# A change to a kernel

A Trainium2 kernel in Tile for eight cores. Each change is traced through the code before it is run; then its result is given, and at the end why.

## The inputs

From the reference program:

~~~python
D_MODEL = 1024
BATCH = 1
SEQ = 1024
DEPTH = 1
CHUNK = 128
SG_HEADS = 8
SG_WIDTH = D_MODEL
SG_HEAD_DIM = SG_WIDTH // SG_HEADS
CV_WIDTH = D_MODEL
CV_K = 31
FFN_DIM = 2816
FFN_K = 3
EPS = 1e-6
IN_COLS = 2 * SG_WIDTH + 2 * CV_WIDTH + 2 * D_MODEL
kernel_name = "hybrid_gmlp_conformer_convffn_encoder"
_drawn_inputs = setup_float32
def setup_float32(seed: int = 0) -> dict:
    key = jax.random.key(0)
    ks = jax.random.split(key, 20)
    f32 = jnp.float32
    L, D = DEPTH, D_MODEL
    def nrm(k, shape, scale):
        return jax.random.normal(k, shape, f32) * scale
    return {
        "x": jax.random.normal(ks[0], (BATCH, SEQ, D), f32),
        "norm1_g": 1.0 + nrm(ks[1], (L, D), 0.02),
        "w_in": nrm(ks[2], (L, D, IN_COLS), D ** -0.5),
        "sg_ln_g": 1.0 + nrm(ks[3], (L, SG_WIDTH), 0.02),
        "sg_ln_b": nrm(ks[4], (L, SG_WIDTH), 0.02),
        "sg_w": nrm(ks[5], (L, SG_HEADS, CHUNK, CHUNK), CHUNK ** -0.5),
        "sg_b": 1.0 + nrm(ks[6], (L, SG_HEADS, CHUNK), 0.1),
        "w_a_out": nrm(ks[7], (L, SG_WIDTH, D), SG_WIDTH ** -0.5),
        "cv_dw_w": nrm(ks[8], (L, CV_K, CV_WIDTH), CV_K ** -0.5),
        "cv_dw_b": nrm(ks[9], (L, CV_WIDTH), 0.02),
        "cv_ln_g": 1.0 + nrm(ks[10], (L, CV_WIDTH), 0.02),
        "cv_ln_b": nrm(ks[11], (L, CV_WIDTH), 0.02),
        "w_b_out": nrm(ks[12], (L, CV_WIDTH, D), CV_WIDTH ** -0.5),
        "w_o": nrm(ks[13], (L, D, D), D ** -0.5),
        "norm2_g": 1.0 + nrm(ks[14], (L, D), 0.02),
        "w_up": nrm(ks[15], (L, D, 2 * FFN_DIM), D ** -0.5),
        "ffn_dw_w": nrm(ks[16], (L, FFN_K, FFN_DIM), FFN_K ** -0.5),
        "ffn_dw_b": nrm(ks[17], (L, FFN_DIM), 0.02),
        "w_down": nrm(ks[18], (L, FFN_DIM, D), FFN_DIM ** -0.5),
        "final_g": 1.0 + nrm(ks[19], (D,), 0.02),
    }
def setup_float32(seed=0):
    import zlib
    import numpy as np
    out = dict(_drawn_inputs(seed))
    spreads = {}
    factors = {'norm1_g': 3.482,
     'sg_ln_g': 8.0,
     'sg_ln_b': 8.0,
     'cv_dw_b': 18.937,
     'cv_ln_g': 62.352,
     'cv_ln_b': 64.0,
     'norm2_g': 12.288,
     'ffn_dw_b': 16.894,
     'final_g': 8.047,
     'sg_b': 3.819}
    for name, (base, spread) in spreads.items():
        noise = np.random.default_rng([zlib.crc32(name.encode()), seed]).standard_normal(out[name].shape)
        drawn = base * np.exp(spread * noise) if base else spread * noise
        out[name] = __import__('jax').numpy.asarray(drawn.astype(out[name].dtype))
    for name, factor in factors.items():
        out[name] = (out[name] * factor).astype(out[name].dtype)
    return out
def setup_inputs():
    return {k: jnp.asarray(v).astype(jnp.bfloat16) for k, v in setup_float32(0).items()}
~~~

## The kernel

This version passes the check below. Lines that stand in the diff are not repeated here, as marked.

~~~python
from contextlib import ExitStack
import concourse.bass as bass
import concourse.tile as tile
from concourse import mybir
from concourse.masks import make_identity
from concourse.replica_groups import get_cc_xor_peer_info
BF = mybir.dt.bfloat16
F32 = mybir.dt.float32
ACT = mybir.ActivationFunctionType
OP = mybir.AluOpType
ALL = ("core_a", "core_b", "hbm")
GROUPS = [list(range(8))]
P = 128
EPS = 1e-6
MB = [128, 128, 96]
def input_shard_spec():
    return {
        "cv_dw_w": (None, None, ALL),
        "cv_dw_b": (None, ALL),
# ... lines 20 to 25 stand in the diff
    out = outs[0]
    V, A, G, PE, SP = nc.vector, nc.scalar, nc.gpsimd, nc.tensor, nc.sync
    pid = SP.partition_id()
    with ExitStack() as ctx:
        sb = ctx.enter_context(tc.sbuf_pool(name="sb", bufs=1))
        ov = ctx.enter_context(tc.sbuf_pool(name="ov", bufs=1))
        rot = ctx.enter_context(tc.sbuf_pool(name="rot", bufs=2))
        ps = ctx.enter_context(tc.psum_pool(name="ps", bufs=6))
        pst = ctx.enter_context(tc.psum_pool(name="pst", bufs=2))
        ET = mybir.EngineType
        ctx.enter_context(tc.manual_schedule(engines={ET.PE, ET.Activation, ET.DVE, ET.SP, ET.Pool}))
        def after(dma, ins):
            tc.add_manual_dep(
                dma.ins,
                ins.ins.name,
                mybir.DependencyInfo(mybir.DependencyClass.Sync, mybir.DependencyReason.DATA),
                reason="pace",
            )
        def T(shape, dt, name):
            return sb.tile(list(shape), dt, name=name)
        def O(shape, dt, name, kb):
            return ov.tile(list(shape), dt, name=name, offset=int(kb * 1024))
        def MM(shape=(P, 512)):
            return ps.tile(list(shape), F32, tag="mm", name="mm")
        def TP():
            return pst.tile([P, 4, P], BF, tag="tp", name="tp")
        nrecv = T([P, 8, 1024], BF, "nrecv")
        uvrecv = T([P, 8, 256], BF, "uvrecv")
        grecv = T([P, 8, 256], BF, "grecv")
# ... lines 55 to 64 stand in the diff
        g1 = T([P, 8], BF, "g1")
        SP.dma_start(out=g1[:], in_=ins["norm1_g"][0].rearrange("(k p) -> p k", p=P))
        win_ag = O([P, 8, 2, P], BF, "win_ag", 0)
        win_uv = O([P, 8, 256], BF, "win_uv", 4)
        win_gg = O([P, 8, 256], BF, "win_gg", 8)
        def wslice(c0, n, k0, k1):
            return w_in[0, k0 * P : k1 * P, bass.ds(pid * n + c0, n)].rearrange("(k p) c -> p k c", p=P)
        for k0 in (0, 4):
            for gi, c0 in ((1, 3072), (0, 2048)):
                SP.dma_start(out=win_ag[:, k0 : k0 + 4, gi, :], in_=wslice(c0, 128, k0, k0 + 4))
        taps = T([32, P], BF, "taps")
        G.memset(taps[:], 0.0)
        SP.dma_start(out=taps[0:31, :], in_=ins["cv_dw_w"][0])
        cvb = T([P, 1], BF, "cvb")
        SP.dma_start(out=cvb[:], in_=ins["cv_dw_b"].rearrange("o c -> c o"))
        warm = T([P, 512], BF, "warm")
        V.memset(warm[:], 0.0)
        wact = T([P, 1], F32, "wact")
        V.memset(wact[:], 0.0)
        A.activation(wact[:], wact[:], ACT.Gelu_apprx_tanh)
        ident = T([P, P], BF, "ident")
        make_identity(nc, ident[:])
        mhalf = T([P, 1], F32, "mhalf")
        G.memset(mhalf[:], -0.5)
        ones = T([P, P], BF, "ones")
        G.memset(ones[:], 1.0)
        identf = T([P, P], F32, "identf")
        V.tensor_copy(identf[:], ident[:])
        onesf = T([P, P], F32, "onesf")
        G.memset(onesf[:], 1.0)
        hT = O([P, 1056], BF, "hT", 26.5)
        G.memset(hT[:, 0:15], 0.0)
        G.memset(hT[:, 1039:1056], 0.0)
        def warmup(n):
            pm = MM()
# ... lines 100 to 106 stand in the diff
                s = sems.pop()
                n = cc.remote_dma_broadcast_einops(dst, src, remote_sem=s, **kw)
                cc.wait_inc(s, n, acquire=[dst])
            def a2a(dst, src):
                send(dst, src, rearrange="R p S f -> S p R f")
            def ag(dst, src):
                send(dst, src, repeat="R p f -> S p R f")
            def rstd(ssq, n):
                t = rot.tile([P, 1], F32, name="rs_t")
                if n == 2:
                    G.tensor_scalar(t[:], ssq[:, 0:1], ssq[:, 1:2], EPS, OP.add, OP.add)
                else:
                    G.tensor_scalar(t[:], ssq[:, 0:1], EPS, None, OP.add)
                r = rot.tile([P, 1], F32, name="rs_r")
                G.tensor_tensor(r[:], t[:], mhalf[:], OP.pow)
                return r
            def sumsq(src, dst):
                junk = rot.tile([P, 512], BF, name="junk")
                A.activation(junk[:], src, ACT.Square, scale=1.0 / 32, accum_out=dst)
            nsend = T([P, 8, P], BF, "nsend")
            nfl = nsend[:].rearrange("p a b -> p (a b)")
            def transposes(src, h):
                tp = TP()
                for k in range(4):
                    PE.transpose(tp[:, k, :], src[:, (h * 4 + k) * P : (h * 4 + k + 1) * P], ident[:])
                return tp
            def send_T(src, g, k0, k1):
                tp = TP()
                for k in range(k0, k1):
                    PE.transpose(tp[:, k - k0, :], src[:, k * P : (k + 1) * P], ident[:])
                e = V.tensor_tensor(
                    nsend[:, k0:k1, :],
                    tp[:, 0 : k1 - k0, :],
                    g[:, k0:k1].unsqueeze(2).to_broadcast([P, k1 - k0, P]),
                    OP.mult,
                )
                sl = slice(k0 * P, k1 * P)
                ag(nrecv[:, :, sl], nfl[:, sl])
                return e
            def send_row(r, dst):
                pr = pst.tile([1, P], F32, tag="tp", name="pr")
                PE.matmul(pr[:], r[:], identf[:], start=True, stop=True)
                rs = rot.tile([1, 2, P], BF, name="rs_row")
                V.tensor_copy(rs[:, 0, :], pr[:])
                e = V.tensor_tensor(rs[:, 1, :], pr[:], rs[:, 0, :], OP.subtract)
                ag(dst[:].rearrange("o r a t -> o r (a t)"), rs[:].rearrange("o a t -> o (a t)"))
                return e
            Rb = T([P, 1024], F32, "Rb")
            def bcast_row(row):
                for t in range(2):
                    pr = pst.tile([P, 512], F32, tag="tp", name="prb")
                    for a in range(2):
                        m = PE.matmul(
                            pr[:].rearrange("p (r t) -> p r t", r=4),
                            ones[0:1, :],
                            row[:, t * 4 : (t + 1) * 4, a, :],
                            start=(a == 0),
                            stop=(a == 1),
                        )
                    A.copy(Rb[:, t * 512 : (t + 1) * 512], pr[:])
                return m
            nr = nrecv[:].rearrange("p r (k t) -> p r k t", k=8)
            warmup(10)
            ss1 = T([P, 2], F32, "ss1")
            sumsq(xo[:, 0:512], ss1[:, 0:1])
            junkv = rot.tile([P, 512], BF, name="junk")
            V.scalar_tensor_tensor(
                junkv[:], xo[:, 512:1024], 1.0 / 1024, xo[:, 512:1024], OP.mult, OP.mult, accum_out=ss1[:, 1:2]
            )
            r1 = rstd(ss1, 2)
            nn = T([P, 1024], BF, "nn")
            V.tensor_scalar(nn[:, 0:512], xo[:, 0:512], r1[:], None, OP.mult)
            A.activation(nn[:, 512:1024], xo[:, 512:1024], ACT.Copy, scale=r1[:])
            for p in PIECES:
                send_T(nn, g1, *p)
            wsc = MM((P, 4, 8))
            for b in range(4):
                for j in range(4):
                    PE.matmul(
                        wsc[32 * j : 32 * j + 32, b, :],
                        taps[:, 32 * b : 32 * b + 32],
                        ident[0:32, 8 * j : 8 * j + 8],
                        start=True,
                        stop=True,
                        tile_position=(0, 32 * j),
                    )
            e4 = T([P, 32], BF, "e4")
            for j in range(4):
                G.tensor_copy(e4[32 * j : 32 * j + 32, :], ident[32 * j : 32 * j + 32, 32 * j : 32 * j + 32])
            cw = T([P, 32, 32], BF, "cw")
            V.scalar_tensor_tensor(
                cw[:],
                e4[:].unsqueeze(1).to_broadcast([P, 32, 32]),
                0.5,
                wsc[:].rearrange("p b i -> p (b i)").unsqueeze(2).to_broadcast([P, 32, 32]),
                OP.mult,
                OP.mult,
            )
            warmup(1)
            agmm = []
            acc = {(gi, t): MM() for t in range(2) for gi in (1, 0)}
            for k in range(8):
                for (gi, t), pm in acc.items():
                    m = PE.matmul(
                        pm[:].rearrange("p (r t) -> p r t", r=4),
                        win_ag[:, k, gi, :],
                        nr[:, t * 4 : (t + 1) * 4, k, :],
                        start=(k == 0),
                        stop=(k == 7),
                    )
                    agmm.append(m)
            for k0 in (0, 4):
                d = SP.dma_start(out=win_uv[:, k0 : k0 + 4, :], in_=wslice(0, 256, k0, k0 + 4))
                if k0 == 0:
                    after(d, agmm[4])
            for k0 in (0, 4):
                d = SP.dma_start(out=win_gg[:, k0 : k0 + 4, :], in_=wslice(4096, 256, k0, k0 + 4))
            sgw = O([P, 8, P], BF, "sgw", 20.5)
            SP.dma_start(out=sgw[:], in_=ins["sg_w"][0].rearrange("h i j -> i h j"))
            sgb = T([P, 8], BF, "sgb")
            SP.dma_start(out=sgb[:], in_=ins["sg_b"][0].rearrange("h i -> i h"))
            gB, bB = O([P, 1024], BF, "gB", 22.5), O([P, 1024], BF, "bB", 24.5)
            SP.dma_start(out=gB[:], in_=ins["sg_ln_g"].broadcast_to([P, 1024]))
            SP.dma_start(out=bB[:], in_=ins["sg_ln_b"].broadcast_to([P, 1024]))
            cg, cb, g2 = (T([P, 8], BF, n) for n in ("cg", "cb", "g2"))
            for t, n in ((cg, "cv_ln_g"), (cb, "cv_ln_b"), (g2, "norm2_g")):
                SP.dma_start(out=t[:], in_=ins[n][0].rearrange("(k p) -> p k", p=P))
            wa, wb, wo = (T([P, 8, 1024], BF, n) for n in ("wa", "wb", "wo"))
            def load_rows(w, name):
                v = ins[name][0].rearrange("(r p) c -> p r c", p=P)
                first = None
                for r in range(8):
                    for i in range(2):
                        sl = slice(i * 512, (i + 1) * 512)
                        d = SP.dma_start(out=w[:, r, sl], in_=v[:, r, sl])
                        first = first or d
# ... lines 243 to 249 stand in the diff
                )
            for j in range(4):
                for b in range(4):
                    (SP if b % 2 else G).dma_start(
                        out=X[32 * j : 32 * j + 32, b, 0:1031],
                        in_=hT[32 * b : 32 * b + 32, 8 * j : 8 * j + 1031],
                    )
            load_rows(wa, "w_a_out")
            load_rows(wb, "w_b_out")
            load_rows(wo, "w_o")
            wup = T([P, 8, 704], BF, "wup")
            for k0 in range(0, 8, 2):
                for i in range(2):
                    SP.dma_start(
                        out=wup[:, k0 : k0 + 2, i * 352 : (i + 1) * 352],
                        in_=ins["w_up"][0, k0 * P : (k0 + 2) * P, bass.ds(pid * 352 + i * 2816, 352)].rearrange(
                            "(k p) c -> p k c", p=P
                        ),
                    )
            fw, fb = T([P, 3, 3], BF, "fw"), T([P, 3], BF, "fb")
            G.memset(fw[:, 2, :], 0.0)
            G.memset(fb[:, 2:3], 0.0)
            for b in range(3):
# ... lines 273 to 297 stand in the diff
            sgbf = T([P, 8], F32, "sgbf")
            V.tensor_copy(sgbf[:], sgb[:])
            cgh, cbh = T([P, 8], F32, "cgh"), T([P, 8], F32, "cbh")
            V.tensor_scalar(cgh[:], cg[:], 0.5, None, OP.mult)
            V.tensor_scalar(cbh[:], cb[:], 0.5, None, OP.mult)
            def natural(w, c):
                pm = MM((P, 256))
                for k in range(8):
                    PE.matmul(pm[:], nr[:, c, k, :], w[:, k, :], start=(k == 0), stop=(k == 7))
                return pm
            uvsend = O([P, 8, 256], BF, "uvsend", 30.75)
# ... lines 309 to 314 stand in the diff
                for i in range(8):
                    for b in range(4):
                        PE.matmul(
                            pc[32 * b : 32 * b + 32, :],
                            cw[:, b * 8 + i, :],
                            X[:, b, i + t * 512 : i + t * 512 + 512],
                            start=(i == 0),
                            stop=(i == 7),
                            tile_position=(0, 32 * b),
                        )
                sl = slice(t * 4, t * 4 + 4)
                pv = pc[:].rearrange("p (s t) -> p s t", s=4)
# ... lines 327 to 333 stand in the diff
            pstat = MM((P, 8, 2))
            for s in range(8):
                PE.matmul(pstat[:, s, 0:1], csend[:, s, :], ones[:, 0:1], start=True, stop=True)
                PE.matmul(pstat[:, s, 1:2], csq[:, s, :], ones[:, 0:1], start=True, stop=True)
            ssend = T([P, 8, 2], F32, "ssend")
            V.tensor_copy(ssend[:], pstat[:])
            a2a(srecv[:], ssend[:])
            gate(1)
            gate(2)
            gate(3)
            st, mv = T([P, 2, 6], F32, "st"), T([P, 2], F32, "mv")
            vr = uvrecv[:].rearrange("p a b -> p (a b)")
            for i in range(2):
# ... lines 347 to 359 stand in the diff
                for j in range(4):
                    h = i * 4 + j
                    PE.matmul(
                        pm[:, j * P : (j + 1) * P], wsT[:, h, :], vn[:, h * P : (h + 1) * P], start=True, stop=True
                    )
                pmx.append(pm)
            tot, sm = T([P, 2], F32, "tot"), T([P, 4], F32, "sm")
            V.tensor_reduce(tot[:], srecv[:].rearrange("p r f -> p f r"), mybir.AxisListType.X, OP.add)
            V.tensor_scalar(sm[:, 0:2], tot[:], 1.0 / 1024, None, OP.mult)
            V.tensor_tensor(sm[:, 2:3], sm[:, 0:1], sm[:, 0:1], OP.mult)
            V.tensor_tensor(sm[:, 3:4], sm[:, 1:2], sm[:, 2:3], OP.subtract)
            V.tensor_scalar(sm[:, 3:4], sm[:, 3:4], 0.0, None, OP.max)
            rc = rstd(sm[:, 3:4], 1)
            for h in range(8):
                if h == 3:
                    dgs = T([P, 2, P], F32, "dgs")
                    V.tensor_scalar(dgs[:, 0, :], identf[:], rc[:], None, OP.mult)
                    V.tensor_scalar(dgs[:, 1, :], dgs[:, 0, :], sm[:, 0:1], None, OP.mult)
                sl = slice(h * P, (h + 1) * P)
                V.scalar_tensor_tensor(
                    sgu[:, sl], pmx[h // 4][:, (h % 4) * P : (h % 4 + 1) * P], sgbf[:, h : h + 1], vr[:, sl], OP.add, OP.mult
                )
            gate(6)
            gate(7)
            a2a(grecv[:], gsend[:])
            def evac(tp, dst, h, eng=V):
                if eng is A:
# ... lines 387 to 400 stand in the diff
                    grecv[:, first + i * 2 : first + (i + 1) * 2, :],
                    1.0,
                    pm[:].rearrange("p (r c) -> p r c", r=2),
                    OP.add,
                    OP.mult,
                )
            pya = [MM(), MM()]
            for i, h in ((0, 0), (1, 0), (0, 1), (1, 1)):
                for r in range(h * 4, h * 4 + 4):
                    PE.matmul(
                        pya[i][:], sguT[:, r, :], wa[:, r, i * 512 : (i + 1) * 512], start=(r == 0), stop=(r == 7)
                    )
            cn, ct, cy = (O([P, 8, P], BF, n, kb) for n, kb in (("cn", 26.5), ("ct", 28.75), ("cy", 30.75)))
            sT = csq
            m1 = O([P, 1024], F32, "m1", 20.5)
            mg = vn
            mT = sguT
            for q in range(2):
                sl = slice(q * 4, q * 4 + 4)
                V.tensor_tensor(cn[:, sl, :], crecv[:, sl, :], rb[:, 0:1, :].to_broadcast([P, 4, P]), OP.mult)
                V.tensor_tensor(cn[:, sl, :], cn[:, sl, :], rb[:, 1:2, :].to_broadcast([P, 4, P]), OP.subtract)
                for r in range(q * 4, q * 4 + 4):
                    A.activation(ct[:, r, :], cn[:, r, :], ACT.Tanh, bias=cbh[:, r : r + 1], scale=cgh[:, r : r + 1])
                    G.tensor_scalar(cy[:, r, :], cn[:, r, :], cgh[:, r : r + 1], cbh[:, r : r + 1], OP.mult, OP.add)
            for q in range(2):
                for r in range(q * 4, q * 4 + 4, 2):
                    V.scalar_tensor_tensor(
                        sT[:, r : r + 2, :], ct[:, r : r + 2, :], 1.0, cy[:, r : r + 2, :], OP.add, OP.mult
                    )
                gated(pya[q], q, 0, m1[:, q * 512 : (q + 1) * 512])
            w2 = wup[:].rearrange("p k (two c) -> p k two c", two=2)
            w2a = O([P, 8, 2, 64], BF, "w2a", 32.75)
            for gv in range(2):
                G.tensor_copy(w2a[:, :, gv, :], w2[:, :, gv, 256:320])
            pyb = [MM(), MM()]
            pho = [MM(), MM()]
            def wb_mm(i, r0, r1):
                for r in range(r0, r1):
                    PE.matmul(
                        pyb[i][:], sT[:, r, :], wb[:, r, i * 512 : (i + 1) * 512], start=(r == 0), stop=(r == 7)
                    )
            def wo_mm(i, r0, r1):
                for r in range(r0, r1):
                    PE.matmul(
                        pho[i][:], mT[:, r, :], wo[:, r, i * 512 : (i + 1) * 512], start=(r == 0), stop=(r == 7)
                    )
            def merge(i):
                sl = slice(i * 512, (i + 1) * 512)
                m2 = rot.tile([P, 512], F32, name="f4", bufs=4)
                gated(pyb[i], i, 4, m2[:])
                V.tensor_tensor(mg[:, sl], m2[:], m1[:, sl], OP.add)
            wb_mm(0, 0, 8)
            merge(0)
            wb_mm(1, 0, 6)
            evac(transposes(mg, 0), mT, 0, A)
            wb_mm(1, 6, 8)
            merge(1)
            wo_mm(0, 0, 4)
            wo_mm(1, 0, 3)
# ... lines 460 to 466 stand in the diff
            def hq(q):
                sl = slice(q * 256, (q + 1) * 256)
                V.scalar_tensor_tensor(
# ... lines 470 to 477 stand in the diff
            send_T(hb, g2f, 0, 1)
            send_T(hb, g2f, 1, 2)
            wo_mm(1, 7, 8)
            hq(2)
            hq(3)
            send_T(hb, g2f, 2, 4)
            hfull(1)
            hfull(0)
            send_T(hb, g2f, 4, 6)
            send_T(hb, g2f, 6, 8)
# ... lines 488 to 493 stand in the diff
            def up(accs, c0, ks, hook=None):
                for k in ks:
                    for (b, t), pm in accs.items():
                        m = MB[b]
                        PE.matmul(
                            pm[:m].rearrange("p (r t) -> p r t", r=4),
                            wup[:, k, c0 + b * P : c0 + b * P + m],
                            nr[:, t * 4 : (t + 1) * 4, k, :],
                            start=(k == 0),
                            stop=(k == 7),
                        )
            gT = [O([P, 1026], BF, f"gT{b}", 34.75 + 2.25 * b) for b in range(3)]
            for b in range(3):
                G.memset(gT[b][:, 0:1], 0.0)
                G.memset(gT[b][:, 1025:1026], 0.0)
            def gate_out(accs):
                for (b, t), pm in accs.items():
                    m = MB[b]
                    sl = slice(t * 512, (t + 1) * 512)
                    V.tensor_tensor(gT[b][:m, 1 + t * 512 : 1 + (t + 1) * 512], pm[:m], Rb[:m, sl], OP.mult)
# ... lines 514 to 528 stand in the diff
                A.activation(
                    ac[:m],
                    gT[b][:m, 1 + t * 512 : 513 + t * 512],
                    ACT.Identity,
                    bias=fbf[:m, b : b + 1],
                    scale=fwf[:m, b, 1:2],
                )
            def tap02(b, t):
                m = MB[b]
                o = t * 512
# ... lines 539 to 563 stand in the diff
                    PE.matmul(
                        pA[t][:].rearrange("p (r t) -> p r t", r=4),
                        w2a[:, k, :, :].rearrange("p a b -> p (a b)"),
                        nr[:, t * 4 : (t + 1) * 4, k, :],
                        start=(k == 0),
                        stop=(k == 7),
                    )
            pB = MM()
            for k in range(8):
                for j in range(4):
                    gv, t = divmod(j, 2)
                    PE.matmul(
                        pB[32 * j : 32 * j + 32].rearrange("p (r t) -> p r t", r=4),
                        w2[:, k, gv, 320:352],
                        nr[:, t * 4 : (t + 1) * 4, k, :],
                        start=(k == 0),
# ... lines 580 to 595 stand in the diff
                    gT[2][64:96, 1 + t * 512 : 1 + (t + 1) * 512],
                    pB[32 * t : 32 * t + 32],
# ... lines 598 to 685 stand in the diff
~~~

## The check

Each version is built for the chip and then run in the instruction-level simulator with its race detector on. The run must end, and the outputs must be finite and agree with the reference within bounds. A version can fail by a data race, a semaphore race, a deadlock, NaN or inf, wrong values, a read of memory that it has not written, or a refusal by the build. The simulator fills memory that was never written with NaN and refuses most reads of bytes that still belong to an earlier tile. Tile gives a tile its slot at its first write; tiles of one tag take their slots in the order in which the code first writes them, while other ready work may be reordered; a deadlock over slots is found when the kernel is built.

## Change 1, to the kernel above

~~~diff
--- before.py
+++ after.py
@@ -20,6 +20,8 @@
         "ffn_dw_w": (None, None, ALL),
         "ffn_dw_b": (None, ALL),
         "x": (None, ALL, None),
+        "w_down": (None, None, "core_a"),
+        "final_g": ("core_a",),
     }
 def kernel(tc: tile.TileContext, ins: dict, outs: list) -> None:
     nc = tc.nc
@@ -55,10 +57,10 @@
         crecv = T([P, 8, P], BF, "crecv")
         srecv = T([P, 8, 2], F32, "srecv")
         rrow = T([1, 8, 2, P], BF, "rrow")
-        arecv = [T([P, 8, P], BF, f"arecv{b}") for b in range(3)]
-        r3recv = T([P, 8], F32, "r3recv")
-        G.memset(r3recv[:], 0.0)
-        recvs = [nrecv, r3recv, uvrecv, grecv, crecv, srecv, rrow, *arecv]
+        arecv = {(b, t): T([P, 8, P], BF, f"arecv{b}{t}") for b in range(3) for t in range(2)}
+        res = T([P, 2, 513], F32, "res")
+        fin = T([P, 8, 516], BF, "fin")
+        recvs = [nrecv, uvrecv, grecv, crecv, srecv, rrow, res, fin, *arecv.values()]
         w_in = ins["w_in"]
         xo = T([P, 1024], BF, "xo")
         SP.dma_start(out=xo[:], in_=ins["x"][0])
@@ -100,7 +102,7 @@
             for _ in range(n):
                 PE.matmul(pm[:], warm[:, 0:P], warm[:], start=True, stop=True)
         PIECES = [(0, 1), (1, 2), (2, 4), (4, 6), (6, 8)]
-        nsems = 2 * len(PIECES) + 1 + 4 + 3 + 12
+        nsems = 2 * len(PIECES) + 1 + 4 + 6 + 1 + 4
         with tc.collective(replica_groups=GROUPS, shared_outs=[t[:] for t in recvs], sems=nsems) as cc:
             sems = list(cc.sems)
             def send(dst, src, **kw):
@@ -243,7 +245,7 @@
                 return first
             X = O([P, 4, 1032], BF, "X", 12)
             for t in range(2):
-                tg = rot.tile([P, 512], BF, name="tg", bufs=4)
+                tg = rot.tile([P, 512], BF, name="tg")
                 A.activation(tg[:], acc[1, t][:], ACT.Tanh, scale=0.5)
                 V.scalar_tensor_tensor(
                     hT[:, 15 + t * 512 : 15 + (t + 1) * 512], tg[:], 1.0, acc[0, t][:], OP.add, OP.mult
@@ -273,25 +275,16 @@
                 m = MB[b]
                 SP.dma_start(out=fw[:m, b, :], in_=ins["ffn_dw_w"][0, :, b * P : b * P + m].rearrange("k c -> c k"))
                 SP.dma_start(out=fb[:m, b : b + 1], in_=ins["ffn_dw_b"][:, b * P : b * P + m].rearrange("o c -> c o"))
-            fg = T([P, 1024], BF, "fg")
-            SP.dma_start(out=fg[:], in_=ins["final_g"][:].unsqueeze(0).broadcast_to([P, 1024]))
-            wd = [T([P, 8, 1024], BF, "wd0"), wa, None]
+            fg = T([P, 512], BF, "fg")
+            SP.dma_start(out=fg[:], in_=ins["final_g"][:].unsqueeze(0).broadcast_to([P, 512]))
+            wd = [T([P, 8, 512], BF, "wd0"), T([P, 8, 512], BF, "wd1"), None]
             wdv = ins["w_down"][0].rearrange("(r f) c -> f r c", r=8)
             def load_wd(b, r0=0, r1=8):
                 ds = []
                 for r in range(r0, r1):
-                    for i in range(2):
-                        sl = slice(i * 512, (i + 1) * 512)
-                        d = SP.dma_start(out=wd[b][: MB[b], r, sl], in_=wdv[b * P : b * P + MB[b], r, sl])
-                        ds.append(d)
+                    ds.append(SP.dma_start(out=wd[b][: MB[b], r, :], in_=wdv[b * P : b * P + MB[b], r, :]))
                 return ds[0]
-            load_wd(0, 0, 3)
-            wsT = O([P, 8, P], BF, "wsT", 28.75)
-            for h in range(2):
-                tp = TP()
-                for k in range(4):
-                    PE.transpose(tp[:, k, :], sgw[:, h * 4 + k, :], ident[:])
-                V.tensor_copy(wsT[:, h * 4 : h * 4 + 4, :], tp[:])
+            load_wd(0, 0, 6)
             g2f = T([P, 8], F32, "g2f")
             V.tensor_copy(g2f[:], g2[:])
             fwf, fbf = T([P, 3, 3], F32, "fwf"), T([P, 3], F32, "fbf")
@@ -309,6 +302,12 @@
             for c in range(8):
                 A.activation(uvsend[:, c, :], natural(win_uv, c)[:], ACT.Gelu_apprx_tanh)
             a2a(uvrecv[:], uvsend[:])
+            wsT = O([P, 8, P], BF, "wsT", 28.75)
+            for h in range(2):
+                tp = TP()
+                for k in range(4):
+                    PE.transpose(tp[:, k, :], sgw[:, h * 4 + k, :], ident[:])
+                V.tensor_copy(wsT[:, h * 4 : h * 4 + 4, :], tp[:])
             csend, csq = T([P, 8, P], BF, "csend"), T([P, 8, P], BF, "csq")
             for t in range(2):
                 pc = MM()
@@ -327,7 +326,7 @@
                 A.activation(csend[:, sl, :], pv, ACT.Identity, bias=cvb[:, 0:1])
                 V.tensor_tensor(csq[:, sl, :], csend[:, sl, :], csend[:, sl, :], OP.mult)
             a2a(crecv[:], csend[:])
-            gsend = T([P, 8, 256], BF, "gsend")
+            gsend = O([P, 8, 256], BF, "gsend", 0)
             def gate(c):
                 A.activation(gsend[:, c, :], natural(win_gg, c)[:], ACT.Tanh, scale=0.5)
             gate(0)
@@ -347,13 +346,13 @@
                 V.bn_stats(st[:, i, :], vr[:, 1024 + i * 512 : 1536 + i * 512])
             V.bn_aggr(mv[:], st[:])
             rv = rstd(mv[:, 1:2], 1)
-            vn = T([P, 1024], BF, "vn")
+            vn = O([P, 1024], BF, "vn", 4)
             V.tensor_scalar(vn[:], vr[:, 1024:2048], mv[:, 0:1], rv[:], OP.subtract, OP.mult)
             V.tensor_tensor(vn[:], vn[:], gB[:], OP.mult)
             V.tensor_tensor(vn[:], vn[:], bB[:], OP.add)
             gate(4)
             gate(5)
-            sgu = T([P, 1024], BF, "sgu")
+            sgu = O([P, 1024], BF, "sgu", 6)
             pmx = []
             for i in range(2):
                 pm = MM()
@@ -387,14 +386,14 @@
                     A.copy(dst[:, h * 4 : h * 4 + 4, :], tp[:])
                 else:
                     V.tensor_copy(dst[:, h * 4 : h * 4 + 4, :], tp[:])
-            sguT = T([P, 8, P], BF, "sguT")
+            sguT = O([P, 8, P], BF, "sguT", 14)
             evac(transposes(sgu, 0), sguT, 0, A)
             pb = MM((P, 2, P))
             PE.matmul(pb[:], onesf[:], dgs[:], start=True, stop=True)
             rb = T([P, 2, P], BF, "rb")
             V.tensor_copy(rb[:], pb[:])
             evac(transposes(sgu, 1), sguT, 1, A)
-            wd[2] = O([P, 8, 1024], BF, "wd2", 0)
+            wd[2] = O([P, 8, 512], BF, "wd2", 0)
             def gated(pm, i, first, dst):
                 V.scalar_tensor_tensor(
                     dst.rearrange("p (r c) -> p r c", r=2),
@@ -460,7 +459,7 @@
             evac(transposes(mg, 1), mT, 1, A)
             wo_mm(1, 3, 4)
             wo_mm(0, 4, 8)
-            hh = O([P, 1024], F32, "hh", 26.5)
+            hx = O([P, 2, 513], F32, "hx", 26.5)
             hb = sgu
             ss2 = T([P, 2], F32, "ss2")
             halves = [slice(i * 512, (i + 1) * 512) for i in range(2)]
@@ -470,8 +469,8 @@
                     hb[:, sl], pho[q // 2][:, (q % 2) * 256 : (q % 2 + 1) * 256], 0.5, xo[:, sl], OP.mult, OP.add
                 )
             def hfull(i):
-                V.scalar_tensor_tensor(hh[:, halves[i]], pho[i][:], 0.5, xo[:, halves[i]], OP.mult, OP.add)
-                sumsq(hh[:, halves[i]], ss2[:, i : i + 1])
+                V.scalar_tensor_tensor(hx[:, i, 0:512], pho[i][:], 0.5, xo[:, halves[i]], OP.mult, OP.add)
+                sumsq(hx[:, i, 0:512], ss2[:, i : i + 1])
             hq(0)
             hq(1)
             wo_mm(1, 4, 7)
@@ -488,6 +487,7 @@
             r2 = rstd(ss2, 2)
             r2k = T([P, 1], F32, "r2k")
             G.tensor_copy(r2k[:], r2[:])
+            G.tensor_copy(hx[:, :, 512:513], r2[:].unsqueeze(1).to_broadcast([P, 2, 1]))
             warmup(1)
             V.tensor_copy(fwf[:], fw[:])
             V.tensor_copy(fbf[:], fb[:])
@@ -514,15 +514,31 @@
             g01 = {(b, t): MM() for b in range(2) for t in range(2)}
             up(g01, 0, range(0, 3))
             row = send_row(r2k, rrow)
-            after(load_wd(0, 3, 8), row)
+            after(load_wd(0, 6, 8), row)
             load_wd(1)
             load_wd(2)
+            rsem = sems.pop()
+            for arm in tc.SwitchCoreId([ET.Pool]):
+                rank = arm.logical % 8
+                ph = rank // 4
+                mate = get_cc_xor_peer_info(arm.logical, 4, node_id_4=arm.node_id_4)
+                cc.remote_dma(
+                    res[:, ph, :],
+                    hx[:, 1 - ph, :],
+                    remote_sem=rsem,
+                    pid=mate.peer_pid,
+                    routing_id=mate.peer_routing_id,
+                    dma_engine_mask=mate.peer_dma_mask,
+                )
+                G.tensor_copy(res[:, ph, :], hx[:, ph, :])
+                cc.wait_inc(rsem, bin(mate.peer_dma_mask).count("1"), acquire=[res[:, 1 - ph, :]])
             up(g01, 0, range(3, 7))
             bcast_row(rrow)
             up(g01, 0, range(7, 8))
-            gate_out({k: v for k, v in g01.items() if k[0] == 0})
-            asends = [rot.tile([P, 8, P], BF, name="asend", bufs=3) for b in range(3)]
-            acs, ges, pvs = {}, {}, {}
+            gate_out(g01)
+            asends = {(b, t): O([P, 8, P], BF, f"asend{b}{t}", 8 + 2 * (b * 2 + t)) for b in range(3) for t in range(2)}
+            ge = {(b, t): O([P, 512], BF, f"ge{b}{t}", 20.5 + b * 2 + t) for b in range(3) for t in range(2)}
+            acs, pvs = {}, {}
             def tap1(b, t):
                 m = MB[b]
                 ac = acs[b, t] = rot.tile([P, 512], F32, name="f4", bufs=4)
@@ -539,25 +555,21 @@
                 ac = acs[b, t]
                 V.scalar_tensor_tensor(ac[:m], gT[b][:m, o : 512 + o], fwf[:m, b, 0:1], ac[:m], OP.mult, OP.add)
                 V.scalar_tensor_tensor(ac[:m], gT[b][:m, 2 + o : 514 + o], fwf[:m, b, 2:3], ac[:m], OP.mult, OP.add)
-                ge = ges[b, t] = rot.tile([P, 512], BF, name="tg", bufs=4)
-                A.activation(ge[:m], ac[:m], ACT.Gelu_apprx_tanh)
-            def conv(b):
-                tap1(b, 0)
-                tap1(b, 1)
-                tap02(b, 0)
-                tap02(b, 1)
+                A.activation(ge[b, t][:m], ac[:m], ACT.Gelu_apprx_tanh)
             def times_val(b, t, rows, pv):
                 V.tensor_tensor(
-                    asends[b][rows, t * 4 : (t + 1) * 4, :],
-                    ges[b, t][rows].rearrange("p (s t) -> p s t", s=4),
+                    asends[b, t][rows, 0:4, :],
+                    ge[b, t][rows].rearrange("p (s t) -> p s t", s=4),
                     pv.rearrange("p (s t) -> p s t", s=4),
                     OP.mult,
                 )
-            def values(b):
-                for t in range(2):
-                    pvs[b, t] = MM()
-                    up({(b, t): pvs[b, t]}, 352, range(8))
-            values(0)
+            def exchange(b, t):
+                m = MB[b]
+                V.tensor_copy(asends[b, t][:m, 4:8, :], asends[b, t][:m, 0:4, :])
+                a2a(arecv[b, t][:m], asends[b, t][:m])
+            def values(b, t):
+                pvs[b, t] = MM()
+                up({(b, t): pvs[b, t]}, 352, range(8))
             pA = [MM(), MM()]
             for t in range(2):
                 for k in range(8):
@@ -580,16 +592,18 @@
                         stop=(k == 7),
                         tile_position=(0, 32 * j),
                     )
-            values(1)
-            conv(0)
-            gate_out({k: v for k, v in g01.items() if k[0] == 1})
-            for t in range(2):
-                times_val(0, t, slice(0, P), pvs[0, t][:])
-            a2a(arecv[0][:], asends[0][:])
+            values(0, 0)
+            values(1, 0)
+            values(0, 1)
+            values(1, 1)
+            for b, t in ((0, 0), (1, 0)):
+                tap1(b, t)
+                tap02(b, t)
             for t in range(2):
                 sl = slice(t * 512, (t + 1) * 512)
                 V.tensor_tensor(gT[2][0:64, 1 + t * 512 : 1 + (t + 1) * 512], pA[t][0:64], Rb[0:64, sl], OP.mult)
-            conv(1)
+            tap1(0, 1)
+            tap02(0, 1)
             for t in range(2):
                 sl = slice(t * 512, (t + 1) * 512)
                 V.tensor_tensor(
@@ -598,88 +612,108 @@
                     Rb[32 * t : 32 * t + 32, sl],
                     OP.mult,
                 )
-            conv(2)
-            for t in range(2):
-                times_val(1, t, slice(0, P), pvs[1, t][:])
-            a2a(arecv[1][:], asends[1][:])
-            for t in range(2):
+            def third(t):
                 times_val(2, t, slice(0, 64), pA[t][64:128])
                 times_val(2, t, slice(64, 96), pB[64 + 32 * t : 96 + 32 * t])
-            a2a(arecv[2][:96], asends[2][:96])
-            cols = [(0, 512), (512, 768), (768, 1024)]
-            py = [MM((P, c1 - c0)) for c0, c1 in cols]
-            for b in (0, 1, 2):
-                m = MB[b]
-                for i, (c0, c1) in enumerate(cols):
+                exchange(2, t)
+            def whole(b, t):
+                times_val(b, t, slice(0, P), pvs[b, t][:])
+                exchange(b, t)
+            for t in range(2):
+                tap1(2, t)
+                tap02(2, t)
+                if t == 0:
+                    tap1(1, 1)
+                    tap02(1, 1)
+            third(0)
+            whole(0, 0)
+            third(1)
+            whole(1, 0)
+            whole(0, 1)
+            whole(1, 1)
+            land = [fin, nrecv]
+            cols = [(0, 256), (256, 512)]
+            def ssv(t):
+                return land[t][:, :, 512:516].bitcast(F32)
+            def down(t, i):
+                c0, c1 = cols[i]
+                py = MM((P, c1 - c0))
+                order = (2, 0, 1)
+                for b in order:
+                    m = MB[b]
                     for r in range(8):
                         PE.matmul(
-                            py[i][:],
-                            arecv[b][:m, r, :],
+                            py[:],
+                            arecv[b, t][:m, r, :],
                             wd[b][:m, r, c0:c1],
-                            start=(b == 0 and r == 0),
-                            stop=(b == 2 and r == 7),
+                            start=(b == order[0] and r == 0),
+                            stop=(b == order[-1] and r == 7),
                         )
-            ss3 = T([P, 4], F32, "ss3")
-            hf = m1
-            for i, (c0, c1) in enumerate(cols):
-                V.scalar_tensor_tensor(hh[:, c0:c1], py[i][:], r2k[:], hh[:, c0:c1], OP.mult, OP.add)
+                y = rot.tile([P, 512], F32, name="f4", bufs=4)
+                V.scalar_tensor_tensor(y[:, 0:256], py[:], res[:, t, 512:513], res[:, t, c0:c1], OP.mult, OP.add)
                 junk = rot.tile([P, 512], BF, name="junk")
                 A.activation(
-                    junk[:, 0 : c1 - c0], hh[:, c0:c1], ACT.Square, scale=1.0 / 32, accum_out=ss3[:, i : i + 1]
-                )
-                dst = nfl if i == 0 else hf
-                V.tensor_tensor(dst[:, c0:c1], hh[:, c0:c1], fg[:, c0:c1], OP.mult)
+                    junk[:, 0:256], y[:, 0:256], ACT.Square, scale=1.0 / 32, accum_out=ssv(t)[:, 0, i : i + 1]
+                )
+                V.tensor_tensor(land[t][:, 0, c0:c1], y[:, 0:256], fg[:, c0:c1], OP.mult)
             def peers_of(arm):
                 rank = arm.logical % 8
                 return rank, [
                     get_cc_xor_peer_info(arm.logical - rank + r, r, node_id_4=arm.node_id_4) for r in range(1, 8)
                 ]
-            def collect(arm, dst, src, sem):
+            def give(arm, t, i, sem):
                 rank, peers = peers_of(arm)
+                c0, c1 = cols[i]
+                c1 += 4 * i
                 if rank:
                     me = peers[rank - 1]
                     cc.remote_dma(
-                        dst(rank, rank + 1),
-                        src,
-                        remote_sem=sem[rank // 2],
+                        land[t][:, rank, c0:c1],
+                        land[t][:, 0, c0:c1],
+                        remote_sem=sem,
                         pid=me.peer_pid,
                         routing_id=me.peer_routing_id,
                         dma_engine_mask=me.peer_dma_mask,
                     )
-                else:
-                    for j in range(4):
-                        rs = [r for r in (2 * j, 2 * j + 1) if r]
-                        n = sum(bin(peers[r - 1].peer_dma_mask).count("1") for r in rs)
-                        cc.wait_inc(sem[j], n, acquire=[dst(rs[0], rs[-1] + 1)])
-            def slot(i):
-                return lambda r0, r1: nrecv[:, r0:r1, halves[i]]
-            fsem = [[sems.pop() for _ in range(4)] for _ in range(3)]
+            def take(arm, t, i, sem):
+                rank, peers = peers_of(arm)
+                c0, c1 = cols[i]
+                c1 += 4 * i
+                if not rank:
+                    n = sum(bin(p.peer_dma_mask).count("1") for p in peers)
+                    cc.wait_inc(sem, n, acquire=[land[t][:, 1:8, c0:c1]])
+            def factors(t):
+                s2 = rot.tile([P, 4, 2], F32, name="s2")
+                G.tensor_tensor(s2[:], ssv(t)[:, 0:4, :], ssv(t)[:, 4:8, :], OP.add)
+                s1 = rot.tile([P, 4], F32, name="s1")
+                G.tensor_tensor(s1[:], s2[:, :, 0], s2[:, :, 1], OP.add)
+                G.tensor_scalar(s1[:], s1[:], EPS, None, OP.add)
+                r3 = rot.tile([P, 4], F32, name="r3")
+                G.tensor_tensor(r3[:], s1[:], mhalf[:].to_broadcast([P, 4]), OP.pow)
+                return r3
+            def finish(t, r3):
+                v = land[t][:, :, 0:512].rearrange("p (h c) d -> p c h d", h=2)
+                for c in range(4):
+                    if c % 2:
+                        A.activation(v[:, c], v[:, c], ACT.Copy, scale=r3[:, c : c + 1])
+                    else:
+                        V.tensor_scalar(v[:, c], v[:, c], r3[:, c : c + 1], None, OP.mult)
+                    r0 = (4 * t + c) * P
+                    SP.dma_start(out=out[0, r0 : r0 + P, :].rearrange("p (h d) -> p h d", h=2), in_=v[:, c])
+            fsem = {(t, i): sems.pop() for t in range(2) for i in range(2)}
+            for i in range(2):
+                down(0, i)
+                for arm in tc.SwitchCoreId([ET.Pool]):
+                    give(arm, 0, i, fsem[0, i])
+            down(1, 0)
             for arm in tc.SwitchCoreId([ET.Pool]):
-                collect(arm, slot(0), nfl[:, halves[0]], fsem[0])
-            s01 = rot.tile([P, 1], F32, name="rs_s")
-            G.tensor_tensor(s01[:], ss3[:, 0:1], ss3[:, 1:2], OP.add)
-            t3 = rot.tile([P, 1], F32, name="rs_t")
-            G.tensor_scalar(t3[:], ss3[:, 2:3], s01[:], EPS, OP.add, OP.add)
-            r3 = T([P, 1], F32, "r3")
-            G.tensor_tensor(r3[:], t3[:], mhalf[:], OP.pow)
-            A.activation(nfl[:, halves[1]], hf[:, halves[1]], ACT.Copy, scale=r3[:])
+                give(arm, 1, 0, fsem[1, 0])
+                for i in range(2):
+                    take(arm, 0, i, fsem[0, i])
+            finish(0, factors(0))
+            down(1, 1)
             for arm in tc.SwitchCoreId([ET.Pool]):
-                collect(arm, lambda r0, r1: r3recv[:, r0:r1], r3[:], fsem[1])
-                collect(arm, slot(1), nfl[:, halves[1]], fsem[2])
-            own = T([P, 512], BF, "own")
-            V.tensor_scalar(own[:], nfl[:, halves[0]], r3[:], None, OP.mult)
-            SP.dma_start(out=out[0, 0:P, halves[0]], in_=own[:])
-            SP.dma_start(out=out[0, 0:P, halves[1]], in_=nfl[:, halves[1]])
-            ranks = [(1, 2), (2, 4), (4, 6), (6, 8)]
-            def rows_out(i, r0, r1):
-                SP.dma_start(
-                    out=out[0, r0 * P : r1 * P, halves[i]].rearrange("(r p) d -> p r d", p=P),
-                    in_=nrecv[:, r0:r1, halves[i]],
-                )
-            for rs in ranks:
-                for r in range(*rs):
-                    v = nrecv[:, r, halves[0]]
-                    V.tensor_scalar(v, v, r3recv[:, r : r + 1], None, OP.mult)
-                rows_out(0, *rs)
-            for rs in ranks:
-                rows_out(1, *rs)
+                give(arm, 1, 1, fsem[1, 1])
+                for i in range(2):
+                    take(arm, 1, i, fsem[1, i])
+            finish(1, factors(1))
~~~

### Trace

1. The diff, hunk by hunk.
- Spec: `w_down` and `final_g` are sharded over `core_a` (512 columns).
- Receives: six `arecv`; new `res` [P,2,513] F32 and `fin` [P,8,516] BF; `r3recv` and its memset go.
- `nsems` becomes 10+1+4+6+1+4 = 26.
- `tg` drops to 2 bufs.
- `fg` and `wd` are halved; `wd1` gets its own tile.
- `wsT` moves behind the `uvrecv` exchange.
- `gsend`, `vn`, `sgu`, `sguT` and `wd2` take offsets 0, 4, 6, 14 and 0 in `ov`.
- `hh` becomes `hx` [P,2,513], with rstd in column 512.
- A new exchange with the rank xor 4 fills `res`.
- `asends` and `ge` become `ov` tiles at 8..20 and 20.5..26.5 KiB.
- The order of values, taps and exchanges changes (tags mm, f4).
- The tail is rewritten: `down`, `give`, `take`, `factors`, `finish` over `land = [fin, nrecv]`.

2. Semaphores. Pops: five `send_T` for `nn`, five for `hb`, one `send_row`, four a2a (uv, c, s, g), six `exchange`, `rsem`, four `fsem`. The sum is 26, equal to `nsems`. Each semaphore serves one wait, so no increments of two stages share one.

3. Overlay offsets. `hx` takes 2·513·4 = 4104 bytes from 27136, ending at 31240; `cy` starts at 31488. It covers `cn` and `ct`, which `sT` has consumed before `hfull`. `gsend` 0..4 covers `win_ag`, whose matmuls end before `hT`. `vn` and `sgu` cover `win_uv`, whose last reader is `natural(win_uv, 7)`, ahead of the uv exchange. `sguT` 14..16 lies in `X`, whose last reader is the conv for t=1. `wd2` 0..8 is loaded after `send_row`, behind the transposes of `hb` and `mg`. `asends` reach 18+2 = 20 over dead `win_gg`, `X` and `sguT` (as `mT`, last read in `wo_mm(1, 7, 8)`). `ge` ends at 26.5, over dead `sgw`, `m1` and `bB`. All earlier users precede in dataflow.

4. Does the sb space grow too far? Growth: `arecv` +6 KiB, `res` +4, `fin` +8. Reductions: `fg` 1, `gsend` 4, `vn`, `sgu` and `sguT` 6, asend slots 6, `tg` 2, `own` 1. `wd0` and `wd1` together equal the old `wd0`. Over `sb` and `rot` together the net is about 2 KiB less.

5. PSUM slots, 6 of tag mm. `g01` takes four and `pA` two. `pB` and values (0,0), (1,0), (0,1) take the four that `gate_out(g01)` frees. `values(1, 1)` is a seventh live tile. Can it block for ever? It waits for `pA[0]`, last read in `third(0)`. On DVE the work up to `third(0)` needs `g01`, `pA` and `pB`, none of it `pvs[1, 1]`; `whole(1, 1)` is last. PE blocks for a time only. `f4` holds at most a few `ac` tiles, each released after its Gelu, before the reuse as `y`. No cycle.

6. The mate exchange. Rank 1 (ph=0), mate 5 (ph=1). Rank 1 sends `hx[:, 1]` into rank 5's `res[:, 0]`; rank 5 sends `hx[:, 0]` into rank 1's `res[:, 1]`. Rank 1 copies `hx[:, 0]` into its `res[:, 0]` and waits with `acquire=[res[:, 1 - ph, :]]`. So `res[:, t]` holds token chunk 4t + rank%4, column half ph. `hx[:, :, 512:513]` is written by Pool from `r2` before the send. Reads of `res` in `down` are covered on every rank.

7. The a2a. `asends[b, t][:m, 4:8]` copies 0:4, so destination S gets chunk S%4 of half t: the same tokens as `res[:, t]`. For b=2, rows 0:64 and 64:96 are both written before the `[:96]` exchange. `wd[b]` holds columns of the half given by `core_a`, which as the leading axis of `ALL` matches rank//4. The accumulation order (2, 0, 1) starts at b=2, r=0 and stops at b=1, r=7. The numbers agree for rank 0.

8. May peers overwrite rank 0's `nrecv` while it is still being read? A sender's `give(arm, 1, 0, ...)` follows `down(1, 0)`, which needs `arecv[1, 1]` from all ranks. Rank 0 sends that after `values(1, 1)`, the last reader of `nr`. By the Trainium skill's TensorE page matmuls start and end in program order, so the earlier reads are done. That closes the race.

9. Alignment of `ssv`: a `fin` row is 1032 bytes, an `nrecv` row 2048 bytes, and column 512 starts at byte 1024; all are multiples of 4. Bitcasting 4 BF columns gives 2 F32 columns. `accum_out=ssv(t)[:, 0, i : i + 1]` writes row 0 only.

10. Who writes `fin[:, 1:8]`? Writers of `fin` ahead of `factors(0)` are the local lines into `land[t][:, 0, ...]`, and the remote write `land[t][:, rank, c0:c1]`. Which core is the remote destination? `me = peers[rank - 1]`, with `r` = rank and base `arm.logical - rank + r`, xor rank, gives rank 0. So every send lands on rank 0. `take` agrees: `if not rank:` holds the wait and its acquire of rows 1:8. On ranks 1 to 7 nothing arrives in `fin[:, 1:8]`.

11. Is the reader guarded by rank? The calls are `finish(0, factors(0))` and `finish(1, factors(1))`, outside any `SwitchCoreId` arm. In `factors(0)` Pool executes `G.tensor_tensor(s2[:], ssv(t)[:, 0:4, :], ssv(t)[:, 4:8, :], OP.add)` on all cores. On rank 3, for example, row 0 was written by its own `down(0, 0)` and `down(0, 1)`; rows 1 to 7 by nothing.

12. Could an initial fill cover it? `fin = T([P, 8, 516], BF, "fin")` is followed by the `recvs` list and the loads. The `G.memset` lines cover `taps`, `mhalf`, `ones`, `onesf`, `hT`, `fw`, `fb` and `gT`; none covers `fin`. `fin` is a bufs=1 tile of its own in `sb`, and listing it in `shared_outs` stores nothing. The before version also ran its tail on all cores, but read `nrecv` (filled by the all-gather on every core) and `r3recv`, which had `G.memset(r3recv[:], 0.0)`. That memset was removed and has no successor for `fin`.

13. Consequence on ranks 1 to 7: the add reads never-written bytes, filled with NaN. `s1`, `r3` and the scaled `v[:, c]` then carry NaN, and `finish` also reads `fin[:, 1:8, 0:512]`, equally unwritten, and stores it to `out`.

14. The second half on ranks 1 to 7: `nrecv[:, 1:8, 512:516]` holds old activations reinterpreted as F32. The bytes are written, so no unwritten read occurs, but a negative sum raised to -0.5 would give NaN. This comes later than step 11.

15. Remaining places. `finish` scales `land[t][:, 0]` in place while `give` may still read it as a DMA source; both accesses are local and named, so Tile's tracking orders them. The reads by `factors` on rank 0 follow `take`'s acquires for both i.

16. Weighing. The layout, slots, semaphores and data routing close. The fault that stands is the unguarded `factors(0)` on ranks other than 0: it reads rows 1 to 7 of `fin`, which only rank 0 ever receives, on every schedule. The forecast is a read of never-written memory at that Pool add; the NaN it brings is the same fault seen one instruction later.

Verdict before the run: it reads memory that it has not written, or goes out of bounds (chance of passing: 10 in 100).

### Result

The version read memory that it had not written, or went out of bounds.

~~~text
concourse.bass_interp.WorkerFailure: Worker process crashed during simulation: 2 (exit code 1), 3 (exit code 1), 4 (exit code 1), 5 (exit code 1), 6 (exit code 1), 8 (exit code 1)
Worker 2 raised RuntimeError: Attempt to read data for sbuf tensor fin_126 (id: 19) accessed memory that's partially uninitialized
(The other workers' errors are in this exception's `raised`, and on stderr.)
~~~

## Trying a fix

Steps 10 to 12 found it: worker 2's partially uninitialized `fin_126` is `fin`, read by unguarded `factors(0)` after the `r3recv` memset went. `fin` needs a fill before peers write. Step 14's stale, possibly negative `nrecv` sums need a floor of zero before the power.

~~~diff
--- before.py
+++ after.py
@@ -61,4 +61,5 @@
         res = T([P, 2, 513], F32, "res")
         fin = T([P, 8, 516], BF, "fin")
+        G.memset(fin[:], 0.0)
         recvs = [nrecv, uvrecv, grecv, crecv, srecv, rrow, res, fin, *arecv.values()]
         w_in = ins["w_in"]
@@ -688,5 +689,5 @@
                 s1 = rot.tile([P, 4], F32, name="s1")
                 G.tensor_tensor(s1[:], s2[:, :, 0], s2[:, :, 1], OP.add)
-                G.tensor_scalar(s1[:], s1[:], EPS, None, OP.add)
+                G.tensor_scalar(s1[:], s1[:], 0.0, EPS, OP.max, OP.add)
                 r3 = rot.tile([P, 4], F32, name="r3")
                 G.tensor_tensor(r3[:], s1[:], mhalf[:].to_broadcast([P, 4]), OP.pow)
~~~

The fill gives every core defined rows 1 to 7 of `fin`, ahead of the collective, as `r3recv` had. A true sum of squares is nonnegative, so the floor changes nothing on rank 0 and keeps the power real elsewhere. No space or semaphore is added. Risks are a hidden race in the `nrecv` reuse or the in-place scaling of send sources, and Pool's use of `OP.max`; these are smaller than the cured fault. Chance of passing: 77 in 100.

The patched version produced NaN or inf.

~~~text
concourse.bass_interp.WorkerFailure: Worker process crashed during simulation: 3 (exit code 1), 5 (exit code 1), 8 (exit code 1)
Worker 3 raised bass_rust.NonfiniteError: nrecv_113 has 1 nan elements, 0.0030048076923076925%
(The other workers' errors are in this exception's `raised`, and on stderr.)
~~~

### A second try, on top of the first

The first fault is gone; a second shows. Worker 3's `nrecv_113` has 1 nan among 128 x 260 = 33280 elements, which is 0.0030048 per cent. Only `give(arm, 1, 1, ...)` has that shape: `c0:c1` is 256:516 after `c1 += 4 * i`. Columns 512:516 hold two F32 partial sums that `accum_out` wrote through `bitcast(F32)`, but the transfer names them as BF. The low half of an F32 can be any pattern, and one with all exponent bits set reads as a BF NaN or inf. The change's packed sums set this off, and `fin` carries the same layout. One repair is to put true BF values there. Splitting each sum into a rounded part and a remainder, as `send_row` does, serves both halves and leaves the sends, counts and acquires alone.

~~~diff
--- before.py
+++ after.py
@@ -636,5 +636,5 @@
             cols = [(0, 256), (256, 512)]
             def ssv(t):
-                return land[t][:, :, 512:516].bitcast(F32)
+                return land[t][:, :, 512:516]
             def down(t, i):
                 c0, c1 = cols[i]
@@ -653,9 +653,13 @@
                 y = rot.tile([P, 512], F32, name="f4", bufs=4)
                 V.scalar_tensor_tensor(y[:, 0:256], py[:], res[:, t, 512:513], res[:, t, c0:c1], OP.mult, OP.add)
+                sq = rot.tile([P, 1], F32, name="sq")
                 junk = rot.tile([P, 512], BF, name="junk")
                 A.activation(
-                    junk[:, 0:256], y[:, 0:256], ACT.Square, scale=1.0 / 32, accum_out=ssv(t)[:, 0, i : i + 1]
+                    junk[:, 0:256], y[:, 0:256], ACT.Square, scale=1.0 / 32, accum_out=sq[:]
                 )
                 V.tensor_tensor(land[t][:, 0, c0:c1], y[:, 0:256], fg[:, c0:c1], OP.mult)
+                hi = land[t][:, 0, 512 + 2 * i : 513 + 2 * i]
+                V.tensor_copy(hi, sq[:])
+                V.tensor_tensor(land[t][:, 0, 513 + 2 * i : 514 + 2 * i], sq[:], hi, OP.subtract)
             def peers_of(arm):
                 rank = arm.logical % 8
@@ -685,6 +689,8 @@
                     cc.wait_inc(sem, n, acquire=[land[t][:, 1:8, c0:c1]])
             def factors(t):
+                s4 = rot.tile([P, 4, 4], F32, name="s4")
+                G.tensor_tensor(s4[:], ssv(t)[:, 0:4, :], ssv(t)[:, 4:8, :], OP.add)
                 s2 = rot.tile([P, 4, 2], F32, name="s2")
-                G.tensor_tensor(s2[:], ssv(t)[:, 0:4, :], ssv(t)[:, 4:8, :], OP.add)
+                G.tensor_tensor(s2[:], s4[:, :, 0:2], s4[:, :, 2:4], OP.add)
                 s1 = rot.tile([P, 4], F32, name="s1")
                 G.tensor_tensor(s1[:], s2[:, :, 0], s2[:, :, 1], OP.add)
~~~

Every element sent is now a finite BF value, and the rounded part plus remainder keeps about sixteen bits of each sum, enough for the bounds. The four columns still travel with `i` equal to 1, after both pairs are written. The floor at zero still guards ranks 1 to 7. Two small rotating tiles are added, a minor space risk. The larger risk is a race in the reuse of `nrecv` or in the in-place scaling, which the stop may still hide. Chance of passing: 80 in 100.

The patched version passed the check.

The run confirms that the fill and the split sums together pass the check; the patched version was not run on a chip. It removes both findings, but it only quiets the check: rank 0's result needs neither the fill, whose rows it receives from its peers, nor the split, since the sends move the bytes of the F32 sums unchanged. It gives up exact F32 partial sums. "Only `give(arm, 1, 1, ...)` has that shape" holds for the sends from `nrecv` alone: `give(arm, 0, i, fsem[0, i])` with `i` 1 moves the same shape of `fin`, which the same patch covers. No run tested the floor at zero alone.

## Why change 1 failed

The check states the rule: a version can fail by a read of memory that it has not written; here the Pool add's read, which includes never-written bytes, is refused. Before the change, the buffers of the final gather that the tail on ranks 1 to 7 read were `nrecv`, filled by the all-gather, and `r3recv`, filled by its memset. Padding a count at the join supplies no bytes. The fill of `fin` does not make the unused rows meaningful; ranks 1 to 7 store zeros there. Rank 0 receives all of rows 1:8 before use, so the refused values could reach only results that rank 0 never reads.

The second rule comes from the second run: the simulator judges the elements of an access by the dtype that its access pattern names. Finite F32 sums are not enough where their halves are sent as BF.

On a chip. Only the checker objects to this; by the code and the pages no harm to the result on a chip follows (not run).

The trace in hindsight. Steps 10 to 12 decided the first fault: sends only to rank 0, an unguarded reader, no fill. Step 9 tested the alignment of `ssv` and the F32 view of the local write, but not the BF view under which `give` sends the same bytes, which is where the second fault lay. Step 16's statement that the layout closes, which leaves one fault standing, was therefore false for the check.

Step 13's "then carry NaN" and step 16's echo of it were not run, since the simulator raised at the read. Step 14's possible NaN from a negative sum was not seen either: the first try put a floor at zero before any run reached that power.

Step 7's match of `core_a` with rank//4 and step 15's tracking of `give`'s source rested on no printed line. The pass of the patched version supports both in the simulator.

To carry over. When a change gathers into a new buffer on one rank only, check that every reader after the `SwitchCoreId` join is either guarded by rank or finds bytes written on all the other ranks; a removed memset may have been what wrote them. Where it packs values of another dtype into that buffer, check under which dtype each later access, a send included, names them.
